# A change to a kernel

A Trainium2 kernel in Tile for eight cores. Each change is traced through the code before it is run; then its result is given, and at the end why.

## The inputs

From the reference program:

~~~python
D_MODEL = 1024
BATCH = 1
SEQ = 1024
DEPTH = 1
MIX_WIDTH = D_MODEL
CONV_WIDTH = MIX_WIDTH // 2
CONV_GROUPS = 8
CONV_K = 3
RET_WIDTH = MIX_WIDTH - CONV_WIDTH
RET_HEADS = 4
RET_HEAD_DIM = RET_WIDTH // RET_HEADS
RET_CHUNK = 128
ROPE_BASE = 10000.0
D_FF = 4 * D_MODEL
NORM_EPS = 1e-6
IN_COLS = 3 * CONV_WIDTH + 4 * RET_WIDTH
kernel_name = "hymba_conv_retention_hybrid"
_drawn_inputs = setup_float32
def setup_float32(seed: int = 0) -> dict:
    key = jax.random.key(0)
    ks = jax.random.split(key, 11)
    f32 = jnp.float32
    x = jax.random.normal(ks[0], (BATCH, SEQ, D_MODEL), f32)
    norm1_g = 1.0 + 0.05 * jax.random.normal(ks[1], (D_MODEL,), f32)
    w_in = jax.random.normal(ks[2], (D_MODEL, IN_COLS), f32) * D_MODEL ** -0.5
    conv_w = jax.random.normal(ks[3], (CONV_K, CONV_WIDTH), f32) * CONV_K ** -0.5
    conv_norm_g = 1.0 + 0.05 * jax.random.normal(ks[4], (CONV_WIDTH,), f32)
    ret_norm_g = 1.0 + 0.05 * jax.random.normal(ks[5], (RET_WIDTH,), f32)
    w_out = jax.random.normal(ks[6], (MIX_WIDTH, D_MODEL), f32) * MIX_WIDTH ** -0.5
    norm2_g = 1.0 + 0.05 * jax.random.normal(ks[7], (D_MODEL,), f32)
    w_up = jax.random.normal(ks[8], (D_MODEL, D_FF), f32) * D_MODEL ** -0.5
    w_down = jax.random.normal(ks[9], (D_FF, D_MODEL), f32) * D_FF ** -0.5
    final_norm_g = 1.0 + 0.05 * jax.random.normal(ks[10], (D_MODEL,), f32)
    return {"x": x, "norm1_g": norm1_g, "w_in": w_in, "conv_w": conv_w,
            "conv_norm_g": conv_norm_g, "ret_norm_g": ret_norm_g, "w_out": w_out,
            "norm2_g": norm2_g, "w_up": w_up, "w_down": w_down,
            "final_norm_g": final_norm_g}
def setup_float32(seed=0):
    import zlib
    import numpy as np
    out = dict(_drawn_inputs(seed))
    spreads = {}
    factors = {'ret_norm_g': 3.195, 'conv_norm_g': 2.812}
    for name, (base, spread) in spreads.items():
        noise = np.random.default_rng([zlib.crc32(name.encode()), seed]).standard_normal(out[name].shape)
        drawn = base * np.exp(spread * noise) if base else spread * noise
        out[name] = __import__('jax').numpy.asarray(drawn.astype(out[name].dtype))
    for name, factor in factors.items():
        out[name] = (out[name] * factor).astype(out[name].dtype)
    return out
def setup_inputs():
    return {k: jnp.asarray(v).astype(jnp.bfloat16) for k, v in setup_float32(0).items()}
~~~

## The kernel

This version passes the check below.

~~~python
import numpy as np
import ml_dtypes
from concourse import mybir, bass
from concourse.libnrt import PhysicalAddress, get_dma_mask_from_physical, logical_to_physical_core_id
from concourse.kernels.custom_comms.operand import DstId, remote_transfer
BF = mybir.dt.bfloat16
F32 = mybir.dt.float32
AF = mybir.ActivationFunctionType
ALU = mybir.AluOpType
ET = mybir.EngineType
EPS = 1e-6
def input_shard_spec():
    return {
        "x": (None, "hbm", None),
        "w_up": (None, "hbm"),
        "w_down": (None, "hbm"),
        "final_norm_g": ("hbm",),
    }
def _tables():
    bf = lambda a: np.ascontiguousarray(a.astype(np.float32)).astype(ml_dtypes.bfloat16)
    ident = np.eye(128)
    swap = np.zeros((128, 128))
    for j in range(128):
        swap[(j + 64) % 128, j] = 1.0
    ones = np.full((128, 128), 1.0 / 128)
    blk = np.kron(np.eye(2), np.full((64, 64), 1.0 / 64))
    cst = bf(np.concatenate([ident, swap, ones, blk], axis=1))
    inv = 1.0 / (10000.0 ** (np.arange(64) / 64.0))
    cs = np.zeros((2, 128, 1024))
    for half in range(2):
        ang = inv[:, None] * (np.arange(512) + 512 * half)[None, :]
        cs[half, :, :512] = np.concatenate([np.cos(ang)] * 2, axis=0)
        cs[half, :, 512:] = np.concatenate([-np.sin(ang), np.sin(ang)], axis=0)
    dec = np.zeros((4, 128, 640))
    zeta = np.zeros((4, 128, 5), np.float32)
    r = np.arange(512)
    for h in range(4):
        lg = np.log(1.0 - 2.0 ** (-5.0 - h))
        f = r[None, :128] - np.arange(128)[:, None]
        dec[h, :, :128] = np.where(f >= 0, np.exp(lg * np.maximum(f, 0)), 0.0) * 128 ** -0.5
        dec[h, :, 128:] = np.exp(lg * (r - 511.0))[None, :]
        zeta[h, :, :4] = (np.exp(lg * (511.0 - r)) * 128 ** -0.5).reshape(4, 128).T
        zeta[h, :, 4] = np.exp(lg * 512.0)
    every = np.concatenate([np.kron(np.ones((n, n)), np.eye(128 // n)) for n in (4, 2)], axis=1)
    return cst, bf(cs.reshape(256, 1024)), bf(dec.reshape(512, 640)), zeta.reshape(512, 5), bf(every)
def _phys(lg, arm):
    return logical_to_physical_core_id(lg, arm.node_id_4, trn_type="TRN2")
def _engines(arm, targets):
    base = arm.logical % 128 - arm.logical % 8
    me = arm.pa.phys
    phs = [_phys(base + t, arm) for t in targets]
    legal = [get_dma_mask_from_physical(me, p) for p in phs]
    per = 16 // len(targets)
    order = sorted(range(len(targets)), key=lambda i: bin(legal[i]).count("1"))
    taken, masks = 0, [0] * len(targets)
    narrow = 0
    for l in legal:
        if bin(l).count("1") < 16:
            narrow |= l
    for i in order:
        free = legal[i] & ~taken
        pick = [e for e in range(16) if free >> e & 1 and not narrow >> e & 1]
        pick += [e for e in range(16) if free >> e & 1 and narrow >> e & 1]
        if bin(legal[i]).count("1") < 16:
            pick = [e for e in range(16) if free >> e & 1]
        pick = pick[:per]
        masks[i] = sum(1 << e for e in pick)
        taken |= masks[i]
    return [(PhysicalAddress.from_phys(p), m) for p, m in zip(phs, masks)]
def _spread_engines(arm):
    me = arm.logical % 8
    base = arm.logical % 128 - me
    phs = [_phys(base + t, arm) for t in range(8)]
    legal = [get_dma_mask_from_physical(arm.pa.phys, p) for p in phs]
    far = 0xffff
    for l in legal:
        far &= l
    split = lambda m: [sum(1 << e for e in es) for es in zip(*[iter([e for e in range(16) if m >> e & 1])] * 2)]
    groups = {True: split(0xffff & ~far), False: split(far)}
    if any(len(g) != 4 for g in groups.values()):
        return _engines(arm, list(range(8)))
    masks = [groups[l == 0xffff][(t ^ me) % 4] for t, l in enumerate(legal)]
    if any(masks[a] & masks[b] for a in range(8) for b in range(a)):
        return _engines(arm, list(range(8)))
    return [(PhysicalAddress.from_phys(p), m) for p, m in zip(phs, masks)]
def _gather_masks(arm):
    base = arm.logical % 128 - arm.logical % 8
    return [get_dma_mask_from_physical(_phys(base + t, arm), _phys(base, arm)) for t in range(8)]
def _gather_parts(arm, n):
    m = _gather_masks(arm)[arm.logical % 8]
    es = [e for e in range(16) if m >> e & 1]
    return [sum(1 << e for e in es[q::n]) for q in range(n)]
def _xfer(pa, mask, sem, src, dst):
    return remote_transfer(dst_ids=[DstId(rid=pa.rid, pnc=pa.pnc)], dma_engine_mask=mask,
                           remote_sem=sem.sem, src=src, dst=dst)
def kernel(tc, ins, outs):
    nc = tc.nc
    out = outs[0][0]
    x = ins["x"][0]
    cst_np, cs_np, dec_np, zeta_np, every_np = _tables()
    cst_d = nc.inline_tensor(cst_np, name="cst_d")
    cs_d = nc.inline_tensor(cs_np, name="cs_d")
    dec_d = nc.inline_tensor(dec_np, name="dec_d")
    zeta_d = nc.inline_tensor(zeta_np, name="zeta_d")
    every_d = nc.inline_tensor(every_np, name="every_d")
    PE, ACT, DVE, POOL, SP = nc.tensor, nc.scalar, nc.vector, nc.gpsimd, nc.sync
    SYNC = mybir.DependencyInfo(mybir.DependencyClass.Sync, mybir.DependencyReason.DATA)
    with tc.sbuf_pool(name="sb", bufs=1) as sb, tc.psum_pool(name="ps", bufs=8) as ps:
        def bank(name, dt=F32, w=512):
            return ps.tile([128, w], dt, name=name, tag="b")
        flow = []
        def bulk(out_, in_, depth=3, after=()):
            d = SP.dma_start(out=out_, in_=in_)
            if len(flow) >= depth:
                tc.add_manual_dep(d.ins, flow[-depth].ins.name, SYNC, reason="pace")
            for a in after:
                tc.add_manual_dep(d.ins, a.ins.name, SYNC, reason="pace")
            flow.append(d)
            return d
        xq = [sb.tile([128, 2, 1024], BF, name=f"xq{i}", tag="big4", bufs=4) for i in range(2)]
        xt = [xq[t // 2][:, t % 2, :] for t in range(4)]
        cst = sb.tile([128, 512], BF, name="cst")
        g1v = sb.tile([8, 128], BF, name="g1v")
        ACT.dma_start(out=g1v[:], in_=ins["norm1_g"][:].rearrange("(k p) -> k p", p=128))
        for t, q in enumerate((SP, SP, ACT, SP)):
            q.dma_start(out=xt[t], in_=x[128 * t:128 * t + 128, :])
        nc.scalar.preload_act_table_set("natural_log_exp_and_others")
        ident, swap, ones, blk = (cst[:, 128 * i:128 * i + 128] for i in range(4))
        sin = sb.tile([128, 128], BF, name="sin")
        halo = sb.tile([128, 2], BF, name="halo")
        YR = sb.tile([128, 8, 128], BF, name="YR")
        YC = sb.tile([128, 8, 128], BF, name="YC")
        xr = [sb.tile([128, 512], BF, name=f"xr{s}") for s in range(2)]
        u2P = sb.tile([128, 4, 256], BF, name="u2P")
        ss2P = sb.tile([128, 5], F32, name="ss2P")
        hP = [sb.tile([128, 4, 256], BF, name=f"hP{g}") for g in range(4)]
        PARTS = ((2, 0, 0, 2, 0), (2, 0, 1, 2, 256), (4, 1, 0, 4, 512), (2, 1, 1, 2, 640), (4, 1, 2, 4, 896))
        gat = [sb.tile([128, 4 // g, 2 * g, 1 + 256 // g], F32, name=f"gat{t}") for t, (g, *_) in enumerate(PARTS)]
        warm = sb.tile([128, 512], BF, name="warm")
        DVE.memset(warm[:], 0.0)
        DVE.memset(cst[:, 0:128], 1.0)
        POOL.affine_select(out=cst[:, 0:128], in_=cst[:, 0:128], pattern=[[-1, 128]], compare_op=ALU.is_equal,
                           fill=0.0, base=0, channel_multiplier=1)
        DVE.memset(sin[:], 0.0)
        DVE.memset(halo[:], 0.0)
        eps = sb.tile([128, 1], F32, name="eps")
        DVE.memset(eps[:], EPS)
        pid = SP.partition_id()
        half = SP.snap(pid % 2, min_val=0, max_val=1)
        head = SP.snap(pid // 2, min_val=0, max_val=3)
        hc = SP.snap(head * 128, min_val=0, max_val=384)
        win = ins["w_in"][:].rearrange("(k p) c -> p k c", p=128)
        wz = {}
        wpair = {}
        def load_w(nm, j):
            if nm in "kv":
                wpair["q" if nm == "k" else "g"] = w2 = sb.tile([128, 2, 8, 128], BF, name="wz_" + nm, tag="big4", bufs=4)
                wz[nm] = w2[:, 0]
            elif nm in wpair:
                wz[nm] = wpair[nm][:, 1]
            else:
                wz[nm] = sb.tile([128, 8, 128], BF, name="wz_" + nm)[:]
            bulk(wz[nm], win[:, :, bass.ds(hc + j * 512, 128)], depth=4)
        vec = sb.tile([9, 128], BF, name="vec")
        cs = sb.tile([128, 1024], BF, name="cs")
        dec = sb.tile([128, 640], BF, name="dec")
        zeta = sb.tile([128, 5], F32, name="zeta")
        load_w("k", 4)
        load_w("q", 3)
        load_w("v", 5)
        SP.dma_start(out=cst[:, 128:512], in_=cst_d[:, 128:512])
        bulk(cs[:], cs_d[bass.ds(half * 128, 128), :], depth=4)
        SP.dma_start(out=zeta[:], in_=zeta_d[bass.ds(hc, 128), :])
        load_w("g", 6)
        bulk(dec[:], dec_d[bass.ds(hc, 128), :], depth=4)
        SP.dma_start(out=vec[0:4, :], in_=ins["norm2_g"][:].rearrange("(k p) -> k p", p=128)[bass.ds(half * 4, 4), :])
        SP.dma_start(out=vec[4:7, :], in_=ins["conv_w"][:, bass.ds(hc, 128)])
        SP.dma_start(out=vec[7:8, :], in_=ins["conv_norm_g"][:].rearrange("(a c) -> a c", a=1)[:, bass.ds(hc, 128)])
        SP.dma_start(out=vec[8:9, :], in_=ins["ret_norm_g"][:].rearrange("(a c) -> a c", a=1)[:, bass.ds(hc, 128)])
        load_w("cc", 1)
        load_w("ch", 2)
        load_w("cb", 0)
        wo = sb.tile([128, 8, 512], BF, name="wo")
        wov = ins["w_out"][:].rearrange("(k p) c -> p k c", p=128)
        for kk in (4, 0):
            bulk(wo[:, kk:kk + 4, :], wov[:, kk:kk + 4, bass.ds(half * 512, 512)], depth=2)
        gfg = {g: sb.tile([128, 512 // g], BF, name=f"gf{g}") for g in (4, 2)}
        every = sb.tile([128, 256], BF, name="every")
        with tc.collective(
            replica_groups=[list(range(8))], sems=16,
            shared_outs=[t[:] for t in (sin, halo, YR, YC, *xr, u2P, ss2P, *hP, *gat)],
        ) as cc:
            s_state, s_halo, s_yr, s_yc, s_x, s_u, s_ss = cc.sems[0:7]
            s_h, s_gat = cc.sems[7:11], cc.sems[11:16]
            def pair_send(src, dst, sem, first_only=False):
                for arm in tc.SwitchCoreId([ET.Pool], n=256):
                    me = arm.logical % 8
                    if first_only and me % 2:
                        cc.wait_inc(sem, 16, acquire=[dst])
                        continue
                    (pa, mask), = _engines(arm, [me ^ 1])
                    cc.remote_dma_fused([_xfer(pa, mask, sem, src, dst)])
                if not first_only:
                    cc.wait_inc(sem, 16, acquire=[dst])
            def spread(src, dst, sem):
                for arm in tc.SwitchCoreId([ET.Pool], n=256):
                    me = arm.logical % 8
                    cc.remote_dma_fused([
                        _xfer(pa, mask, sem, src[:, 128 * (t // 2):128 * (t // 2) + 128], dst[:, me, :])
                        for t, (pa, mask) in enumerate(_spread_engines(arm))])
                cc.wait_inc(sem, 16, acquire=[dst[:]])
            def rms_rstd(dst, ss, n, power=-0.5):
                t = sb.tile(list(ss.shape), F32, name="lnt", tag="lnt", bufs=4)
                ACT.activation(t[:], ss, AF.Ln, bias=eps[:], scale=1.0 / n)
                ACT.activation(dst, t[:], AF.Exp, scale=power)
            xT = sb.tile([128, 8, 512], BF, name="xT", tag="big8", bufs=1)
            ss1 = sb.tile([128, 4], F32, name="ss1")
            rs = sb.tile([128, 4], F32, name="rs")
            def square(t, eng):
                junk = sb.tile([128, 1024], BF, name="junk", tag="t2", bufs=4)
                if eng is ACT:
                    ACT.activation(junk[:], xt[t], AF.Square, accum_out=ss1[:, t:t + 1])
                else:
                    DVE.tensor_tensor_reduce(junk[:], xt[t], xt[t], 1.0, 0.0, ALU.mult, ALU.add, accum_out=ss1[:, t:t + 1])
            def z_rows(z, nm, c0, w):
                for k in range(8):
                    PE.matmul(z, lhsT=wz[nm][:, k, :], rhs=xT[:, k, c0:c0 + w], start=(k == 0), stop=(k == 7))
            def z_tile(nm):
                z = bank("z" + nm)
                z_rows(z[:], nm, 0, 512)
                return z
            def halves(nm, between):
                z = bank("z" + nm)
                z_rows(z[:, 0:256], nm, 0, 256)
                between()
                z_rows(z[:, 256:512], nm, 256, 256)
                return z
            def zcopy(z, nm):
                zb = sb.tile([128, 512], BF, name="zb" + nm, tag="zb", bufs=2)
                ACT.copy(zb[:], z[:])
                return zb
            def swapped(zb, nm):
                sw = bank("sw" + nm)
                PE.matmul(sw[:], lhsT=swap, rhs=zb[:], start=True, stop=True)
                return sw
            def rotate(zb, sw, nm, eng):
                a = sb.tile([128, 512], BF, name="ra" + nm)
                b = sb.tile([128, 512], BF, name="rb" + nm)
                rot = sb.tile([128, 512], BF, name="rr" + nm)
                eng.tensor_tensor(a[:], zb[:], csr[:, 0:512], ALU.mult)
                DVE.tensor_tensor(b[:], sw[:], csr[:, 512:1024], ALU.mult)
                DVE.tensor_tensor(rot[:], a[:], b[:], ALU.add)
                return rot
            def group_sq(src, nm, c0, w):
                sq = sb.tile([128, w], BF, name="sq" + nm, tag="sqg", bufs=3)
                ACT.activation(sq[:], src[:, c0:c0 + w], AF.Square)
                return sq
            def group_rstd(dst, sq, mat, nm, c0, w):
                ms = bank("ms" + nm)
                PE.matmul(ms[:, 0:w], lhsT=mat, rhs=sq[:], start=True, stop=True)
                l = sb.tile([128, w], F32, name="l" + nm, tag="lg", bufs=2)
                ACT.activation(l[:], ms[:, 0:w], AF.Ln, bias=eps[:])
                ACT.activation(dst[:, c0:c0 + w], l[:], AF.Exp, scale=-0.5)
            f32t = lambda nm: sb.tile([128, 512], F32, name=nm, tag="f", bufs=5)
            bft = lambda nm: sb.tile([128, 512], BF, name=nm)
            with tc.manual_schedule(engines={ET.PE, ET.DVE, ET.Activation}):
                wp = bank("wp")
                for i in range(5):
                    PE.matmul(wp[:], lhsT=warm[:, 0:128], rhs=warm[:], start=True, stop=True)
                square(0, ACT)
                for t in range(4):
                    n = 5
                    tp, tq = bank("tp", BF, 1024), bank("tq", BF, 1024)
                    for k in range(8):
                        PE.transpose((tp if k < n else tq)[:, 128 * k:128 * k + 128], xt[t][:, 128 * k:128 * k + 128], ident)
                    if t == 0:
                        gp = bank("gp", BF, 1024)
                        PE.transpose(gp[:, 0:8], g1v[:], cst[0:8, 0:8])
                        g1T = sb.tile([128, 8], F32, name="g1T")
                        DVE.tensor_copy(g1T[:], gp[:, 0:8])
                    tv = tp[:].rearrange("p (k r) -> p k r", k=8)
                    c = slice(128 * t, 128 * t + 128)
                    DVE.tensor_tensor(xT[:, 0:n, c], tv[:, 0:n, :], g1T[:, 0:n].rearrange("p (k a) -> p k a", a=1).broadcast_to([128, n, 128]), ALU.mult)
                    for k in range(n, 8):
                        ACT.activation(xT[:, k, c], tq[:, 128 * k:128 * k + 128], AF.Copy, scale=g1T[:, k:k + 1])
                square(1, ACT)
                square(2, DVE)
                square(3, DVE)
                rms_rstd(rs[:], ss1[:], 1024)
                rh = sb.tile([128, 4], BF, name="rh")
                rl0 = sb.tile([128, 4], BF, name="rl0")
                DVE.tensor_copy(rh[:], rs[:])
                DVE.tensor_tensor(rl0[:], rs[:], rh[:], ALU.subtract)
                zk = halves("k", lambda: None)
                zbk = zcopy(zk, "k")
                rsb = sb.tile([128, 512], F32, name="rsb")
                zq = z_tile("q")
                rbp = bank("rbp")
                for t in range(4):
                    for i, p in enumerate((rh, rl0)):
                        PE.matmul(rbp[:, 128 * t:128 * t + 128], lhsT=p[:, t:t + 1].broadcast_to([128, 128]), rhs=ident, start=(i == 0), stop=(i == 1))
                ACT.copy(rsb[:], rbp[:])
                csr = sb.tile([128, 1024], BF, name="csr", tag="t2", bufs=4)
                DVE.tensor_tensor(csr[:].rearrange("p (j r) -> p j r", j=2), cs[:].rearrange("p (j r) -> p j r", j=2),
                                  rsb[:].rearrange("p (j r) -> p j r", j=1).broadcast_to([128, 2, 512]), ALU.mult)
                zbq = zcopy(zq, "q")
                zv = bank("zv")
                for t in range(4):
                    for k in range(8):
                        PE.matmul(zv[:, 128 * t:128 * t + 128], lhsT=xT[:, k, 128 * t:128 * t + 128], rhs=wz["v"][:, k, :],
                                  start=(k == 0), stop=(k == 7))
                    if t == 1:
                        swk = swapped(zbk, "k")
                kr = rotate(zbk, swk, "k", DVE)
                swq = swapped(zbq, "q")
                qr = rotate(zbq, swq, "q", POOL)
                rsb2 = sb.tile([128, 512], F32, name="rsb2")
                POOL.tensor_tensor(rsb2[:], rsb[:], rsb[:], ALU.mult)
                v = sb.tile([128, 4, 128], BF, name="v")
                for t in range(4):
                    ACT.activation(v[:, t, :], zv[:, 128 * t:128 * t + 128], AF.Copy, scale=rs[:, t:t + 1])
                vps = bank("vps", BF, 1024)
                PE.transpose(vps[:, 0:9], vec[:], cst[0:9, 0:9])
                vt = sb.tile([128, 9], F32, name="vt")
                DVE.tensor_copy(vt[:], vps[:, 0:9])
                taps = sb.tile([128, 3, 128], BF, name="taps")
                for j in range(3):
                    ACT.activation(taps[:, j, :], ident, AF.Copy, scale=vt[:, 4 + j:5 + j])
                kz = sb.tile([128, 4, 128], BF, name="kz")
                def key_rows():
                    kt = bank("kt", BF, 1024)
                    for t in range(4):
                        PE.transpose(kt[:, 128 * t:128 * t + 128], kr[:, 128 * t:128 * t + 128], ident)
                    DVE.tensor_tensor(kz[:], kt[:, 0:512].rearrange("p (t d) -> p t d", t=4),
                                      zeta[:, 0:4].rearrange("p (t a) -> p t a", a=1).broadcast_to([128, 4, 128]), ALU.mult)
                zg = halves("g", key_rows)
                zgs, ga, ge, gl, gd = f32t("zgs"), f32t("ga"), f32t("ge"), f32t("gl"), f32t("gd")
                DVE.tensor_tensor(zgs[:], zg[:], rsb[:], ALU.mult)
                st = bank("st")
                for i in (3, 0, 1, 2):
                    for t in range(i + 1):
                        PE.matmul(st[:, 128 * i:128 * i + 128], lhsT=kz[:, t, :], rhs=v[:, t, :], start=(t == 0), stop=(t == i))
                sout = sb.tile([128, 128], BF, name="sout")
                ACT.activation(sout[:], st[:, 384:512], AF.Copy, scale=zeta[:, 4:5])
                sc_in = sb.tile([128, 3, 128], BF, name="sc_in")
                ACT.copy(sc_in[:].rearrange("p t e -> p (t e)"), st[:, 0:384])
                sc = bank("sc")
                for i in range(4):
                    PE.matmul(sc[:, 128 * i:128 * i + 128], lhsT=kr[:, 128 * i:128 * i + 128], rhs=qr[:, 128 * i:128 * i + 128], start=True, stop=True)
                sm = sb.tile([128, 4, 128], BF, name="sm")
                DVE.tensor_tensor(sm[:], sc[:].rearrange("p (t r) -> p t r", t=4),
                                  dec[:, 0:128].rearrange("p (a r) -> p a r", a=1).broadcast_to([128, 4, 128]), ALU.mult)
                qy = bft("qy")
                POOL.tensor_tensor(qy[:], qr[:], dec[:, 128:640], ALU.mult)
                pair_send(sout[:], sin[:], s_state, first_only=True)
                for arm in tc.SwitchCoreId([ET.Pool], n=256):
                    me = arm.logical % 8
                    targets = [me, me ^ 1]
                    cc.remote_dma_fused([
                        _xfer(pa, mask, s_x, xt[me // 2][:, 512 * (t % 2):512 * (t % 2) + 512], xr[me % 2][:])
                        for t, (pa, mask) in zip(targets, _engines(arm, targets))])
                cc.wait_inc(s_x, 16, acquire=[xr[0][:], xr[1][:]])
                ACT.activation(ga[:], zgs[:], AF.Abs)
                ACT.activation(ge[:], ga[:], AF.Exp, scale=-1.0)
                ACT.activation(gl[:], ge[:], AF.Ln, bias=1.0)
                zcc = z_tile("cc")
                ccb = sb.tile([128, 512], F32, name="ccb")
                DVE.tensor_tensor(ccb[:], zcc[:], rsb2[:], ALU.mult)
                DVE.scalar_tensor_tensor(gd[:], zgs[:], 0.0, gl[:], ALU.min, ALU.subtract)
                o = bank("o")
                PE.matmul(o[:], lhsT=sin[:], rhs=qy[:], start=True, stop=False)
                for i in range(4):
                    c = slice(128 * i, 128 * i + 128)
                    if i:
                        PE.matmul(o[:, c], lhsT=sc_in[:, i - 1, :], rhs=qy[:, c], start=False, stop=False)
                    PE.matmul(o[:, c], lhsT=v[:, i, :], rhs=sm[:, i, :], start=False, stop=(i == 3))
                sqr = group_sq(o, "r", 0, 512)
                gs = bft("gs")
                ACT.activation(gs[:], gd[:], AF.Exp)
                sg = bft("sg")
                rr = bft("rr")
                zch = bank("zch")
                u = sb.tile([128, 512], BF, name="u")
                uh = sb.tile([128, 2], BF, name="uh")
                z_rows(zch[:, 256:512], "ch", 256, 256)
                group_rstd(rr, sqr, ones, "r", 0, 512)
                zch2 = bank("zch2")
                z_rows(zch2[:, 0:256], "ch", 0, 256)
                DVE.tensor_tensor(u[:, 256:512], zch[:, 256:512], ccb[:, 256:512], ALU.mult)
                DVE.tensor_copy(uh[:], u[:, 510:512])
                pair_send(uh[:], halo[:], s_halo, first_only=True)
                DVE.tensor_tensor(sg[:], zgs[:], gs[:], ALU.mult)
                DVE.tensor_tensor(u[:, 0:256], zch2[:, 0:256], ccb[:, 0:256], ALU.mult)
                yr0, yr = bft("yr0"), bft("yr")
                DVE.scalar_tensor_tensor(yr0[:], o[:], vt[:, 8:9], rr[:], ALU.mult, ALU.mult)
                yr_i = DVE.tensor_tensor(yr[:], yr0[:], sg[:], ALU.mult)
                spread(yr, YR, s_yr)
                CB = ((0, 256), (256, 256))
                zcb = [bank(f"zcb{i}") for i in range(2)]
                z_rows(zcb[0][:, 0:128], "cb", 0, 128)
                cv, cvh = bank("cv"), bank("cvh")
                for j in (2, 1, 0):
                    PE.matmul(cv[:, 2:512], lhsT=taps[:, j, :], rhs=u[:, j:j + 510], start=(j == 2), stop=(j == 0))
                PE.matmul(cvh[:, 0:2], lhsT=taps[:, 2, :], rhs=u[:, 0:2], start=True, stop=False)
                PE.matmul(cvh[:, 0:2], lhsT=taps[:, 0, :], rhs=halo[:], start=False, stop=False)
                PE.matmul(cvh[:, 0:1], lhsT=taps[:, 1, :], rhs=halo[:, 1:2], start=False, stop=False)
                PE.matmul(cvh[:, 1:2], lhsT=taps[:, 1, :], rhs=u[:, 0:1], start=False, stop=True)
                cr = sb.tile([128, 512], F32, name="cr")
                DVE.tensor_tensor(cr[:, 2:512], cv[:, 2:512], rsb[:, 2:512], ALU.mult)
                DVE.tensor_tensor(cr[:, 0:2], cvh[:, 0:2], rsb[:, 0:2], ALU.mult)
                z_rows(zcb[0][:, 128:256], "cb", 128, 128)
                z_rows(zcb[1][:, 0:256], "cb", 256, 256)
                po = [bank(f"po{i}") for i in range(4)]
                pc = lambda c: po[c][:, 0:256]
                def residual(c):
                    for q in range(2):
                        PE.matmul(pc(c)[:, 128 * q:128 * q + 128], lhsT=xr[q][:, 128 * c:128 * c + 128], rhs=ident, start=(q == 0), stop=False)
                def out_ret(c):
                    for h in range(4):
                        PE.matmul(pc(c), lhsT=wo[:, 4 + h, 128 * c:128 * c + 128], rhs=YR[:, 2 * h:2 * h + 2, :], start=False, stop=False)
                yc0, rc, yc = bft("yc0"), bft("rc"), bft("yc")
                for i, (c0, w) in enumerate(CB):
                    DVE.tensor_tensor(yc0[:, c0:c0 + w], zcb[i][:, 0:w], cr[:, c0:c0 + w], ALU.mult)
                    sq = sb.tile([128, w], BF, name=f"sqc{i}")
                    DVE.tensor_tensor(sq[:], yc0[:, c0:c0 + w], yc0[:, c0:c0 + w], ALU.mult)
                    group_rstd(rc, sq, blk, f"c{i}", c0, w)
                    if i == 0:
                        for c in range(4):
                            residual(c)
                for c0, w in CB:
                    yc_i = DVE.scalar_tensor_tensor(yc[:, c0:c0 + w], yc0[:, c0:c0 + w], vt[:, 7:8], rc[:, c0:c0 + w], ALU.mult, ALU.mult)
                spread(yc, YC, s_yc)
                for c in range(4):
                    out_ret(c)
                hb = sb.tile([128, 4, 256], BF, name="hb")
                u2 = sb.tile([128, 4, 256], BF, name="u2")
                for c in range(4):
                    for h in range(4):
                        PE.matmul(pc(c), lhsT=wo[:, h, 128 * c:128 * c + 128], rhs=YC[:, 2 * h:2 * h + 2, :], start=False, stop=(h == 3))
                    DVE.tensor_scalar(u2[:, c, :], pc(c), vt[:, c:c + 1], None, ALU.mult)
                    ACT.copy(hb[:, c, :], pc(c))
            wu = [sb.tile([128, 8, 512], BF, name=f"wu{g}", tag="big8" if g == 3 else f"wu{g}", bufs=1) for g in range(4)]
            wuv = ins["w_up"][:].rearrange("(k p) c -> p k c", p=128)
            wdv = ins["w_down"][:].rearrange("(f p) c -> p f c", p=128)
            wd = [sb.tile([128, 4, 512], BF, name=f"wd{i}", tag="big4" if i >= 4 else f"wd{i}", bufs=4 if i >= 4 else 1) for i in range(8)]
            def load_up(g, own, after=()):
                if own:
                    bulk(wu[g][:, 0:4, :], wuv[:, bass.ds(half * 4, 4), 512 * g:512 * g + 512], depth=2, after=after)
                else:
                    bulk(wu[g][:, 4:8, :], wuv[:, bass.ds(4 - half * 4, 4), 512 * g:512 * g + 512], depth=2, after=after)
            def load_down(i, after=()):
                off = half * 16 + 4 * i if i < 4 else 16 - half * 16 + 4 * (i - 4)
                bulk(wd[i][:], wdv[:, bass.ds(off, 4), :], depth=2, after=after)
            load_up(0, True)
            load_up(1, True)
            load_up(0, False, after=(yc_i,))
            load_up(1, False)
            load_up(2, True)
            load_up(2, False)
            load_up(3, True)
            load_up(3, False)
            for i in range(8):
                load_down(i)
            for g, t in gfg.items():
                n, w = 128 // g, 512 // g
                for q in range(g):
                    SP.dma_start(out=t[n * q:n * q + n, :], in_=ins["final_norm_g"][w * q:w * q + w].rearrange("(a c) -> a c", a=1).broadcast_to([n, w]))
            SP.dma_start(out=every[:], in_=every_d[:, :])
            pair_send(u2[:], u2P[:], s_u)
            hO = [sb.tile([128, 4, 256], BF, name=f"hO{g}", tag="t2", bufs=4) for g in range(4)]
            pu = {}
            def up(b, ks):
                if b not in pu:
                    pu[b] = bank("pu")
                for j in range(2):
                    f = 256 * (b % 2) + 128 * j
                    for k in ks:
                        PE.matmul(pu[b][:, 256 * j:256 * j + 256], lhsT=wu[b // 2][:, k, f:f + 128],
                                  rhs=(u2 if k < 4 else u2P)[:, k % 4, :], start=(k == 0 and j == 0), stop=(k == 7 and j == 1))
            def relu2(b):
                rl = sb.tile([128, 512], BF, name="rl", tag="rl", bufs=3)
                ACT.activation(rl[:], pu[b][:], AF.Relu)
                j = 2 * (b % 2)
                DVE.tensor_tensor(hO[b // 2][:, j:j + 2, :].rearrange("p j r -> p (j r)"), rl[:], rl[:], ALU.mult)
                if b % 2:
                    pair_send(hO[b // 2][:], hP[b // 2][:], s_h[b // 2])
            for b in range(4):
                up(b, range(4))
            hq = [bank(f"hq{s}") for s in range(2)]
            for g, s, r0, dr, c0 in PARTS:
                n = 128 // g
                for c in range(4):
                    q, o1 = c * g // 4, c0 - 512 * s + 128 * (c % (4 // g))
                    PE.matmul(hq[s][n * q:n * q + n, o1:o1 + 128], lhsT=hb[:, c, 128 * s + r0:128 * s + 128:dr], rhs=ident,
                              start=True, stop=True, tile_position=(0, n * q))
            for b in range(4):
                up(b, range(4, 8))
                relu2(b)
            hres = sb.tile([128, 1024], BF, name="hres")
            for s in range(2):
                DVE.tensor_copy(hres[:, 512 * s:512 * s + 512], hq[s][:])
            ss2 = sb.tile([128, 5], F32, name="ss2")
            junk2 = sb.tile([128, 1024], BF, name="junk2")
            for t, (g, _, _, _, c0) in enumerate(PARTS):
                c1 = c0 + 512 // g
                ACT.activation(junk2[:, c0:c1], hres[:, c0:c1], AF.Square, accum_out=ss2[:, t:t + 1])
            pair_send(ss2[:], ss2P[:], s_ss)
            tot2 = sb.tile([128, 5], F32, name="tot2")
            DVE.tensor_tensor(tot2[:], ss2[:], ss2P[:], ALU.add)
            th, tl = sb.tile([128, 5], BF, name="th"), sb.tile([128, 5], BF, name="tl")
            DVE.tensor_copy(th[:], tot2[:])
            DVE.tensor_tensor(tl[:], tot2[:], th[:], ALU.subtract)
            r2 = sb.tile([128, 10], F32, name="r2")
            for b in range(4, 8):
                up(b, range(8))
                relu2(b)
            fin = [ET.Pool, ET.SP, ET.Activation, ET.DVE]
            hs = [*hO, *hP]
            def rows(pd, fo, w, r2s, h, g):
                hf = sb.tile([128, w], F32, name="hf", tag=f"hf{w}", bufs=2)
                DVE.scalar_tensor_tensor(hf[:], pd, r2s, h, ALU.mult, ALU.add)
                junk3 = sb.tile([128, 512], BF, name="junk3", tag="junk", bufs=2)
                ACT.activation(junk3[:, 0:w], hf[:], AF.Square, accum_out=fo[:, 0:1])
                DVE.tensor_tensor(fo[:, 1:1 + w // 2].bitcast(BF), hf[:], g, ALU.mult)
            pds = {}
            def down(t, fs):
                g, s, r0, dr, _ = PARTS[t]
                n, w = 128 // g, 512 // g
                if t not in pds:
                    pds[t] = bank("pd")
                for f in fs:
                    for j in range(4):
                        for q in range(g):
                            PE.matmul(pds[t][n * q:n * q + n, 0:w], lhsT=hs[f][:, j, 128 * s + r0:128 * s + 128:dr], rhs=wd[f][:, j, w * q:w * q + w],
                                      start=(f == 0 and j == 0), stop=(f == 7 and j == 3), tile_position=(0, n * q))
            def collect(t):
                g, _, _, _, c0 = PARTS[t]
                n, w = 128 // g, 512 // g
                fo = sb.tile([128, 1 + w // 2], F32, name=f"fo{t}")
                i = t if g == 4 else 5 + t
                rows(pds[t][:, 0:w], fo, w, r2[:, i:i + 1], hres[:, c0:c0 + w], gfg[g][:])
                for arm in tc.SwitchCoreId([ET.Pool], n=256):
                    me = arm.logical % 8
                    p, m = me // 2, me % 2
                    pa = PhysicalAddress.from_phys(_phys(arm.logical % 128 - me, arm))
                    p0 = n * (p % g)
                    cc.remote_dma_fused([
                        _xfer(pa, mask, s_gat[t], fo[n * q:n * q + n, :], gat[t][p0:p0 + n, p // g, g * m + q, :])
                        for q, mask in enumerate(_gather_parts(arm, g))])
            def stats(t):
                g = PARTS[t][0]
                cc.wait_inc(s_gat[t], gat_count, acquire=[gat[t][:]])
                tt = sb.tile([128, 4 // g], F32, name=f"tt{t}")
                DVE.tensor_reduce(tt[:], gat[t][:, :, :, 0], mybir.AxisListType.X, ALU.add)
                rt = sb.tile([128, 4 // g], F32, name=f"rt{t}")
                rms_rstd(rt[:], tt[:], 1024)
                return rt
            def store(t, b, rt):
                g, s, r0, dr, _ = PARTS[t]
                w = 512 // g
                ft = sb.tile([128, 2 * g, w], BF, name="ft", tag="f", bufs=5)
                DVE.tensor_scalar(ft[:], gat[t][:, b, :, 1:1 + w // 2].bitcast(BF), rt[:, b:b + 1], None, ALU.mult)
                row = 512 * s + 256 * b + r0
                SP.dma_start(out=out[row:row + 128 * dr - dr + 1:dr, :], in_=ft[:].rearrange("p s c -> p (s c)"))
            def finish(*ts):
                nonlocal gat_count
                for arm in tc.SwitchCoreId(fin, n=256):
                    if arm.logical % 8:
                        continue
                    gat_count = sum(bin(m).count("1") for m in _gather_masks(arm))
                    rt = stats(ts[0])
                    store(ts[0], 0, rt)
                    if len(ts) > 1:
                        rl = stats(ts[1])
                    if PARTS[ts[0]][0] == 2:
                        store(ts[0], 1, rt)
                    if len(ts) > 1:
                        store(ts[1], 0, rl)
            gat_count = 0
            with tc.manual_schedule(engines={ET.PE, ET.DVE, ET.Activation, ET.SP, ET.Pool}):
                tm = bank("tm")
                for i in range(2):
                    for j, t in enumerate((th, tl)):
                        PE.matmul(tm[:, 5 * i:5 * i + 5], lhsT=every[:, 128 * i:128 * i + 128], rhs=t[:], start=(j == 0), stop=(j == 1))
                rms_rstd(r2[:], tm[:, 0:10], 1024, power=-1.0)
                down(0, range(4))
                down(1, range(4))
                down(0, range(4, 8))
                collect(0)
                down(1, range(4, 8))
                collect(1)
                finish(0)
                down(2, range(8))
                collect(2)
                finish(1)
                down(3, range(8))
                finish(2)
                collect(3)
                down(4, range(8))
                collect(4)
                finish(3, 4)
~~~

## The check

Each version is built for the chip and then run in the instruction-level simulator with its race detector on. The run must end, and the outputs must be finite and agree with the reference within bounds. A version can fail by a data race, a semaphore race, a deadlock, NaN or inf, wrong values, a read of memory that it has not written, or a refusal by the build. The simulator fills memory that was never written with NaN and refuses most reads of bytes that still belong to an earlier tile. Tile gives a tile its slot at its first write; tiles of one tag take their slots in the order in which the code first writes them, while other ready work may be reordered; a deadlock over slots is found when the kernel is built. The race detector takes semaphore waits and drains, with what follows from them, as order. Queue order serves between TensorE's matmuls and transposes, except in the row-tile case below; on another engine it does not order a compute instruction's write after an earlier compute instruction's read, whatever the distance. It also counts as data races, when nothing orders them, two engines on one PSUM bank and 32-partition quadrant, reads included; two matmuls from different row tiles of one tiling mode into one bank and quadrant; and two Pool instructions in which different Q7 cores both read or both write the same 16 partitions, the cores being counted from each operand's start partition. A wait on an engine's compute instruction covers its earlier compute instructions. Most reads of SBUF or PSUM bytes last written under another tensor's name are refused, padding included.

## Change 1, to the kernel above

~~~diff
--- before.py
+++ after.py
@@ -106,6 +106,8 @@
     PE, ACT, DVE, POOL, SP = nc.tensor, nc.scalar, nc.vector, nc.gpsimd, nc.sync
     SYNC = mybir.DependencyInfo(mybir.DependencyClass.Sync, mybir.DependencyReason.DATA)
     with tc.sbuf_pool(name="sb", bufs=1) as sb, tc.psum_pool(name="ps", bufs=8) as ps:
+        def part_rows(s, r0, dr, n):
+            return slice(128 * s + r0, 128 * s + r0 + dr * (n - 1) + 1, dr)
         def bank(name, dt=F32, w=512):
             return ps.tile([128, w], dt, name=name, tag="b")
         flow = []
@@ -129,12 +131,12 @@
         sin = sb.tile([128, 128], BF, name="sin")
         halo = sb.tile([128, 2], BF, name="halo")
         YR = sb.tile([128, 8, 128], BF, name="YR")
-        YC = sb.tile([128, 8, 128], BF, name="YC")
+        YC = [sb.tile([128, 8, 64], BF, name=f"YC{i}") for i in range(2)]
         xr = [sb.tile([128, 512], BF, name=f"xr{s}") for s in range(2)]
         u2P = sb.tile([128, 4, 256], BF, name="u2P")
         ss2P = sb.tile([128, 5], F32, name="ss2P")
         hP = [sb.tile([128, 4, 256], BF, name=f"hP{g}") for g in range(4)]
-        PARTS = ((2, 0, 0, 2, 0), (2, 0, 1, 2, 256), (4, 1, 0, 4, 512), (2, 1, 1, 2, 640), (4, 1, 2, 4, 896))
+        PARTS = ((2, 0, 0, 1, 0), (2, 0, 64, 1, 256), (4, 1, 64, 2, 512), (2, 1, 0, 1, 640), (4, 1, 65, 2, 896))
         gat = [sb.tile([128, 4 // g, 2 * g, 1 + 256 // g], F32, name=f"gat{t}") for t, (g, *_) in enumerate(PARTS)]
         warm = sb.tile([128, 512], BF, name="warm")
         DVE.memset(warm[:], 0.0)
@@ -182,16 +184,15 @@
         load_w("cb", 0)
         wo = sb.tile([128, 8, 512], BF, name="wo")
         wov = ins["w_out"][:].rearrange("(k p) c -> p k c", p=128)
-        for kk in (4, 0):
-            bulk(wo[:, kk:kk + 4, :], wov[:, kk:kk + 4, bass.ds(half * 512, 512)], depth=2)
+        bulk(wo[:, 4:8, :], wov[:, 4:8, bass.ds(half * 512, 512)], depth=2)
         gfg = {g: sb.tile([128, 512 // g], BF, name=f"gf{g}") for g in (4, 2)}
         every = sb.tile([128, 256], BF, name="every")
         with tc.collective(
-            replica_groups=[list(range(8))], sems=16,
-            shared_outs=[t[:] for t in (sin, halo, YR, YC, *xr, u2P, ss2P, *hP, *gat)],
+            replica_groups=[list(range(8))], sems=17,
+            shared_outs=[t[:] for t in (sin, halo, YR, *YC, *xr, u2P, ss2P, *hP, *gat)],
         ) as cc:
-            s_state, s_halo, s_yr, s_yc, s_x, s_u, s_ss = cc.sems[0:7]
-            s_h, s_gat = cc.sems[7:11], cc.sems[11:16]
+            s_state, s_halo, s_yr, s_x, s_u, s_ss = cc.sems[0:6]
+            s_yc, s_h, s_gat = cc.sems[6:8], cc.sems[8:12], cc.sems[12:17]
             def pair_send(src, dst, sem, first_only=False):
                 for arm in tc.SwitchCoreId([ET.Pool], n=256):
                     me = arm.logical % 8
@@ -203,10 +204,11 @@
                 if not first_only:
                     cc.wait_inc(sem, 16, acquire=[dst])
             def spread(src, dst, sem):
+                w = dst.shape[2]
                 for arm in tc.SwitchCoreId([ET.Pool], n=256):
                     me = arm.logical % 8
                     cc.remote_dma_fused([
-                        _xfer(pa, mask, sem, src[:, 128 * (t // 2):128 * (t // 2) + 128], dst[:, me, :])
+                        _xfer(pa, mask, sem, src[:, w * (t // 2):w * (t // 2) + w], dst[:, me, :])
                         for t, (pa, mask) in enumerate(_spread_engines(arm))])
                 cc.wait_inc(sem, 16, acquire=[dst[:]])
             def rms_rstd(dst, ss, n, power=-0.5):
@@ -343,7 +345,7 @@
                 sout = sb.tile([128, 128], BF, name="sout")
                 ACT.activation(sout[:], st[:, 384:512], AF.Copy, scale=zeta[:, 4:5])
                 sc_in = sb.tile([128, 3, 128], BF, name="sc_in")
-                ACT.copy(sc_in[:].rearrange("p t e -> p (t e)"), st[:, 0:384])
+                sc_i = ACT.copy(sc_in[:].rearrange("p t e -> p (t e)"), st[:, 0:384])
                 sc = bank("sc")
                 for i in range(4):
                     PE.matmul(sc[:, 128 * i:128 * i + 128], lhsT=kr[:, 128 * i:128 * i + 128], rhs=qr[:, 128 * i:128 * i + 128], start=True, stop=True)
@@ -355,10 +357,12 @@
                 pair_send(sout[:], sin[:], s_state, first_only=True)
                 for arm in tc.SwitchCoreId([ET.Pool], n=256):
                     me = arm.logical % 8
-                    targets = [me, me ^ 1]
+                    p = me // 2
+                    parts = [(t, a) for t in (me, me ^ 1) for a in range(2)]
                     cc.remote_dma_fused([
-                        _xfer(pa, mask, s_x, xt[me // 2][:, 512 * (t % 2):512 * (t % 2) + 512], xr[me % 2][:])
-                        for t, (pa, mask) in zip(targets, _engines(arm, targets))])
+                        _xfer(pa, mask, s_x, xt[p // 2 + 2 * a][64 * (p % 2):64 * (p % 2) + 64, 512 * (t % 2):512 * (t % 2) + 512],
+                              xr[me % 2][64 * a:64 * a + 64, :])
+                        for (t, a), (pa, mask) in zip(parts, _engines(arm, [t for t, _ in parts]))])
                 cc.wait_inc(s_x, 16, acquire=[xr[0][:], xr[1][:]])
                 ACT.activation(ga[:], zgs[:], AF.Abs)
                 ACT.activation(ge[:], ga[:], AF.Exp, scale=-1.0)
@@ -393,8 +397,9 @@
                 DVE.tensor_tensor(u[:, 0:256], zch2[:, 0:256], ccb[:, 0:256], ALU.mult)
                 yr0, yr = bft("yr0"), bft("yr")
                 DVE.scalar_tensor_tensor(yr0[:], o[:], vt[:, 8:9], rr[:], ALU.mult, ALU.mult)
-                yr_i = DVE.tensor_tensor(yr[:], yr0[:], sg[:], ALU.mult)
-                spread(yr, YR, s_yr)
+                byp = lambda a: a[:].rearrange("e (a p r) -> e a p r", a=2, p=4)
+                yr_i = DVE.tensor_tensor(yr[:].rearrange("e (p a r) -> e a p r", a=2, p=4), byp(yr0), byp(sg), ALU.mult)
+                spread(yr[:], YR, s_yr)
                 CB = ((0, 256), (256, 256))
                 zcb = [bank(f"zcb{i}") for i in range(2)]
                 z_rows(zcb[0][:, 0:128], "cb", 0, 128)
@@ -427,18 +432,27 @@
                     if i == 0:
                         for c in range(4):
                             residual(c)
-                for c0, w in CB:
+                for i, (c0, w) in enumerate(CB):
                     yc_i = DVE.scalar_tensor_tensor(yc[:, c0:c0 + w], yc0[:, c0:c0 + w], vt[:, 7:8], rc[:, c0:c0 + w], ALU.mult, ALU.mult)
-                spread(yc, YC, s_yc)
+                    spread(yc[:, c0:c0 + w], YC[i], s_yc[i])
                 for c in range(4):
                     out_ret(c)
                 hb = sb.tile([128, 4, 256], BF, name="hb")
                 u2 = sb.tile([128, 4, 256], BF, name="u2")
+                for i in range(2):
+                    for c in range(4):
+                        for h in range(4):
+                            PE.matmul(pc(c).rearrange("e (m r) -> e m r", m=2)[:, :, 64 * i:64 * i + 64], lhsT=wo[:, h, 128 * c:128 * c + 128],
+                                      rhs=YC[i][:, 2 * h:2 * h + 2, :], start=False, stop=(i == 1 and h == 3))
+                        if i and c % 2 == 0:
+                            DVE.tensor_scalar(u2[:, c, :], pc(c), vt[:, c:c + 1], None, ALU.mult)
+                        elif i:
+                            ACT.activation(u2[:, c, :], pc(c), AF.Copy, scale=vt[:, c:c + 1])
                 for c in range(4):
-                    for h in range(4):
-                        PE.matmul(pc(c), lhsT=wo[:, h, 128 * c:128 * c + 128], rhs=YC[:, 2 * h:2 * h + 2, :], start=False, stop=(h == 3))
-                    DVE.tensor_scalar(u2[:, c, :], pc(c), vt[:, c:c + 1], None, ALU.mult)
-                    ACT.copy(hb[:, c, :], pc(c))
+                    if c % 2 == 0:
+                        ACT.copy(hb[:, c, :], pc(c))
+                    else:
+                        DVE.tensor_copy(hb[:, c, :], pc(c))
             wu = [sb.tile([128, 8, 512], BF, name=f"wu{g}", tag="big8" if g == 3 else f"wu{g}", bufs=1) for g in range(4)]
             wuv = ins["w_up"][:].rearrange("(k p) c -> p k c", p=128)
             wdv = ins["w_down"][:].rearrange("(f p) c -> p f c", p=128)
@@ -451,10 +465,11 @@
             def load_down(i, after=()):
                 off = half * 16 + 4 * i if i < 4 else 16 - half * 16 + 4 * (i - 4)
                 bulk(wd[i][:], wdv[:, bass.ds(off, 4), :], depth=2, after=after)
+            bulk(wo[:, 0:4, :], wov[:, 0:4, bass.ds(half * 512, 512)], depth=2, after=(sc_i,))
             load_up(0, True)
             load_up(1, True)
-            load_up(0, False, after=(yc_i,))
-            load_up(1, False)
+            load_up(0, False, after=(yr_i,))
+            load_up(1, False, after=(yc_i,))
             load_up(2, True)
             load_up(2, False)
             load_up(3, True)
@@ -491,7 +506,7 @@
                 n = 128 // g
                 for c in range(4):
                     q, o1 = c * g // 4, c0 - 512 * s + 128 * (c % (4 // g))
-                    PE.matmul(hq[s][n * q:n * q + n, o1:o1 + 128], lhsT=hb[:, c, 128 * s + r0:128 * s + 128:dr], rhs=ident,
+                    PE.matmul(hq[s][n * q:n * q + n, o1:o1 + 128], lhsT=hb[:, c, part_rows(s, r0, dr, n)], rhs=ident,
                               start=True, stop=True, tile_position=(0, n * q))
             for b in range(4):
                 up(b, range(4, 8))
@@ -531,7 +546,7 @@
                 for f in fs:
                     for j in range(4):
                         for q in range(g):
-                            PE.matmul(pds[t][n * q:n * q + n, 0:w], lhsT=hs[f][:, j, 128 * s + r0:128 * s + 128:dr], rhs=wd[f][:, j, w * q:w * q + w],
+                            PE.matmul(pds[t][n * q:n * q + n, 0:w], lhsT=hs[f][:, j, part_rows(s, r0, dr, n)], rhs=wd[f][:, j, w * q:w * q + w],
                                       start=(f == 0 and j == 0), stop=(f == 7 and j == 3), tile_position=(0, n * q))
             def collect(t):
                 g, _, _, _, c0 = PARTS[t]
@@ -558,10 +573,12 @@
             def store(t, b, rt):
                 g, s, r0, dr, _ = PARTS[t]
                 w = 512 // g
-                ft = sb.tile([128, 2 * g, w], BF, name="ft", tag="f", bufs=5)
-                DVE.tensor_scalar(ft[:], gat[t][:, b, :, 1:1 + w // 2].bitcast(BF), rt[:, b:b + 1], None, ALU.mult)
-                row = 512 * s + 256 * b + r0
-                SP.dma_start(out=out[row:row + 128 * dr - dr + 1:dr, :], in_=ft[:].rearrange("p s c -> p (s c)"))
+                ft = sb.tile([128, 2 * g, w], BF, name="ft", tag="ft", bufs=6)
+                row = 512 * s + 256 * (r0 // 64) + r0 % 64 + 128 * b
+                cuts = (0, g, 2 * g) if t == len(PARTS) - 1 else (0, 2 * g)
+                for q, s0, s1 in zip((SP, ACT), cuts, cuts[1:]):
+                    DVE.tensor_scalar(ft[:, s0:s1], gat[t][:, b, s0:s1, 1:1 + w // 2].bitcast(BF), rt[:, b:b + 1], None, ALU.mult)
+                    q.dma_start(out=out[row:row + 127 * dr + 1:dr, w * s0:w * s1], in_=ft[:, s0:s1].rearrange("p s c -> p (s c)"))
             def finish(*ts):
                 nonlocal gat_count
                 for arm in tc.SwitchCoreId(fin, n=256):
~~~

### Trace

**Step 1. Hunks in order.**
- `part_rows` is a new helper that returns a column slice.
- `YC` splits into two [128, 8, 64] tiles. `PARTS` gets new r0 and dr values.
- The early loop over `kk in (4, 0)` becomes a single load of `wo[:, 4:8, :]`.
- `sems` goes from 16 to 17, the sem slices are renumbered, and `shared_outs` lists both YC tiles.
- `spread` takes its width from `dst.shape[2]`.
- `sc_i` names the copy into `sc_in`.
- The x exchange sends four 64-row pieces per core.
- `yr` is written permuted through 4-D views.
- `yc` is spread in two halves, with `s_yc[0]` and `s_yc[1]`.
- The output projection runs in two passes over `po[0..3]`. The `u2` and `hb` evacuations are shared between DVE and ACT.
- `wo[:, 0:4, :]` is loaded just before `load_up(0, True)`, after `sc_i`. The `after` arguments of two up loads change.
- `hq` and `down` use `part_rows`.
- `store` uses tag "ft" with bufs=6, a new row formula, and a split last store on SP and ACT.

**Step 2. Row ownership.** Do the pieces agree on which rows core pair p holds?
- x: `xt[p // 2 + 2 * a][64 * (p % 2)...]` starts at row 128(p//2) + 256a + 64(p%2) = 64p + 256a. It lands in `xr[me % 2][64a:64a+64]`.
- yr: the output is ordered (p a r) and the inputs (a p r), so the 128-column slice for p holds rows 64p+r and then 256+64p+r. This matches.
- YC[i]: 256/4 = 64 columns, rows 256i + 64p. It is added at columns 128m + 64i.

All three use column 128m + 64a + r of `pc(c)`, so the layout is consistent.

**Step 3. Parts and stores.** `part_rows` gives:
- Part 0: 0:64.
- Part 1: 64:128.
- Part 2: 192:255:2, which is 32 columns.
- Part 3: 128:192.
- Part 4: 193:256:2, which is 32 columns.

For g=2, partition 64(p%2)+i with b=p//2 stores to row 512s + 256a + 128b + 64(p%2) + i, which is the owned row. For g=4, partition 32p+i goes to 768 + 64p + 2i, or 769 + 64p + 2i for part 4, whose last row is 769+254 = 1023. All are in bounds.

In the last part, cuts (0, 4, 8) zip into two trips, SP on 0:4 and ACT on 4:8. Every other part makes one trip. ACT is in `fin`.

**Step 4. Semaphores.** The slices take 6 + 2 + 4 + 5 = 17 of 17. For `s_x`, each core receives 2 senders × 2 pieces × 4 engines (`per = 16 // 4`) = 16, as the wait asks. For each `s_yc[i]`, 8 senders × 2 engines = 16 under the spread masks. Each semaphore serves one exchange, so no other increment can meet either wait. The Pool order send 0, wait 0, send 1, wait 1 is the same on all cores, and each send precedes the waits that need it, so no cycle forms.

**Step 5. Space.** "ft" adds 6 × 2048 = 12288 bytes per partition; YC keeps 2048. Sum with 32-byte padding:
- big4 16384, cst and g1v 1280, the shared tiles before gat 16704, gat 16544, warm and eps 1056.
- Single wz tiles 6144; vec, cs, dec, zeta 3616; wo 8192; gf and every 1280.
- lnt 256, big8 8192, ss1 and rs 64, t2 8192, zb 2048, rotation tiles 6144, sqg 3072, lg 4096, f 10240.
- g1T through qy 10144; ccb through u2 18464.
- wu0-2 and wd0-3 40960, rl 3072.
- hres 2048, junk2 2048, and the small ss2 through r2 tiles 192.
- hf, junk, fo, tt, rt 7648; ft 12288.

The total is 210368. The Trainium skill's SBUF page leaves about 208 KiB, 212992 bytes, after the descriptor scratch. It fits with about 2.6 KB to spare.

**Step 6. PSUM and operands.** `residual(c)` with q=0 has start and clears the bank's bits; q=1, YR and YC come without start and so overwrite or add per column. The strided output [128, 2, 64] addresses columns 64i..64i+63 and 128+64i onward. Over i=0 and i=1 all 256 columns receive their sums. `stop` falls only on the last pass, and the Trainium skill's PSUM page gives the last flag no effect.

Bank c is read by DVE and then ACT (even c), or ACT and then DVE (odd c). These pairs touch one bank, and the framework's bank tracking orders them.

The `yr` operands have three free dims each, and the three-pattern layout has three, since partitions sit outside the pairs. No objection arises there.

**Step 7. The moved weight load.** Who writes `wo[:, 0:4, :]` before its first read? Before the change the loop did it, ahead of everything, with kk = 4 and then kk = 0. Now the early line is only `bulk(wo[:, 4:8, :], ...)`.

Readers in traced order:
- `out_ret(c)` reads `wo[:, 4 + h, ...]`, indices 4..7. These are written.
- The new YC loop reads `lhsT=wo[:, h, 128 * c:128 * c + 128]` with h = 0..3. The first trip, i=0 c=0 h=0, reads index 0, columns 0:128. A middle trip, i=0 c=2 h=1, reads index 1, columns 256:384. The last, i=1 c=3 h=3, reads index 3, columns 384:512.

All of these stand inside the first `tc.manual_schedule` block. The only writer is `bulk(wo[:, 0:4, :], ..., after=(sc_i,))`, which follows that block, after `load_down` is defined.

**Step 8. Can the scheduler still put the load first?** Its `after=(sc_i,)` suggests an intent to run early, behind the ACT copy. That edge only adds a wait on `sc_i`. Dependencies come from the history of accesses as the code is traced. When the matmul at h=0 is traced, the history of those bytes holds no write, so the matmul gets no read-after-write wait. When the DMA is traced, the matmuls are already recorded as readers, so the DMA gets a write-after-read dependency on them.

The order is thus fixed the wrong way round: all 32 matmuls first, then the load. It is no race, because the two are ordered, and no deadlock, because the matmuls wait on nothing from that DMA.

**Step 9. What those bytes hold.** `wo` has its own name as tag and bufs=1, so no earlier tile lived in its slot. The slot exists, since `wo[:, 4:8, :]` was written, but indices 0..3 were never written under any name. The matmul loads unwritten memory as its stationary operand, and NaN would run through `po` into `u2`, `hb` and every output.

**Step 10. Remaining places.** `load_up(0, False, after=(yr_i,))` and `load_up(1, False, after=(yc_i,))` name instructions already traced and only pace SP. Eight ft stores over six slots reuse a slot after an earlier store has drained, which needs nothing later.

**Step 11. Weighing.** One fault stands, certain on every schedule: the YC projection reads `wo[:, 0:4, :]` before anything has written it. NaN is its consequence, and the unwritten read is met first. The forecast is a read of never-written memory, with NaN in an output as the near alternative.

Verdict before the run: it reads memory that it has not written, or goes out of bounds (chance of passing: 4 in 100).

### Result

The version read memory that it had not written, or went out of bounds.

~~~text
concourse.bass_interp.WorkerFailure: Worker process crashed during simulation: 1 (exit code 1), 3 (exit code 1), 4 (exit code 1), 5 (exit code 1), 6 (exit code 1), 7 (exit code 1), 8 (exit code 1)
Worker 1 raised RuntimeError: Attempt to read data for sbuf tensor wo_162 (id: 39) accessed memory that's uninitialized
(The other workers' errors are in this exception's `raised`, and on stderr.)
~~~

## Trying a fix

Steps 7 to 9 found this fault: the message's `wo_162` is `wo`, read uninitialized by the YC matmuls at indices 0 to 3. The repair must trace the load before them; directly after `sc_i`, its pacing edge and place in `flow` stay unchanged.

~~~diff
--- before.py
+++ after.py
@@ -347,4 +347,5 @@
                 sc_in = sb.tile([128, 3, 128], BF, name="sc_in")
                 sc_i = ACT.copy(sc_in[:].rearrange("p t e -> p (t e)"), st[:, 0:384])
+                bulk(wo[:, 0:4, :], wov[:, 0:4, bass.ds(half * 512, 512)], depth=2, after=(sc_i,))
                 sc = bank("sc")
                 for i in range(4):
@@ -466,5 +467,4 @@
                 off = half * 16 + 4 * i if i < 4 else 16 - half * 16 + 4 * (i - 4)
                 bulk(wd[i][:], wdv[:, bass.ds(off, 4), :], depth=2, after=after)
-            bulk(wo[:, 0:4, :], wov[:, 0:4, bass.ds(half * 512, 512)], depth=2, after=(sc_i,))
             load_up(0, True)
             load_up(1, True)
~~~

The write is now traced before every matmul on indices 0 to 3, so each waits for it. No other `bulk` call lies between the old and new places, so pacing keeps its order, and no space is added. `sc_i` needs only weights and tables loaded earlier on SP, so no cycle appears. The remaining risk is a fault behind the first one, in the row pieces, the two YC spreads or the split store; their counts and rows agree on recount. Chance of passing: 86 in 100.

The patched version passed the check.

The patched version passed (not run on a chip). The patch cures the fault: the load now precedes its readers, and `after=(sc_i,)` is kept. It adds no edge beyond the needed one and gives up no part of the change. No hunk was tested alone.

The forecast's "`sc_i` needs only weights and tables loaded earlier on SP" is false: `st` comes from `kz` and `v`, which also need `x`, with `xt[2]` and `g1v` loaded on ACT.

## Why change 1 failed

The deciding rule comes from how Tile records accesses: a read depends only on writes traced before it, and an added edge delays an instruction without moving it ahead of code already traced. Before the change, the loop `for kk in (4, 0)` protected these lines by loading both halves before the collective opened.

A chip would be harmed too (not run): nothing orders the load before the matmuls, so the projection would use whatever bytes lay in SBUF.

The trace in hindsight. The forecast before the run was right, and steps 7 to 9 decided it.

Step 4 is false in "The Pool order send 0, wait 0, send 1, wait 1": `cc.wait_inc` by default executes nothing and holds no engine, so Pool runs only the sends; readers of `YC[i]` wait. Its counts of 16 also rest on engine masks from a library not printed.

Step 5's total recounts to 210368. The patched version's pass settles for the simulator the doubts on row layout, space, semaphore counts and `yr` views, which it keeps. No second fault showed.

To carry over. When a load is moved or split in a Tile kernel, check that it is traced before the first read of those bytes; an added dependency on an earlier instruction delays the load but does not move it ahead of readers already traced.
